# A change to a kernel

A Trainium2 kernel in Tile. Each change is traced through the code before it is run; then its result is given, and at the end why.

## The inputs

From the reference program:

~~~python
D_MODEL = 1024
BATCH = 1
SEQ = 128
DEPTH = 2
DEC_BATCH = 1
DEC_SEQ = 256
PAST_LEN = 128
GRID_W = 64
MIX_GROUP = D_MODEL // 4
NA_DH = 64
NA_HEADS = MIX_GROUP // NA_DH
NA_WIN_R = 8
NA_WIN_C = 16
NA_BAND = 2 * NA_WIN_C
S5_CH = MIX_GROUP
S5_GROUP = 16
S5_GROUPS = S5_CH // S5_GROUP
S5_N = 64
GQ_DH = 64
GQ_HEADS = MIX_GROUP // GQ_DH
GQ_KV = GQ_HEADS // 2
MLA_V = 64
MLA_HEADS = MIX_GROUP // MLA_V
MLA_NOPE = 64
MLA_ROPE = 32
MLA_QK = MLA_NOPE + MLA_ROPE
MLA_QLORA = (3 * D_MODEL) // 16
MLA_KVLORA = D_MODEL // 8
NA_IN = 3 * NA_HEADS * NA_DH
S5_IN = S5_CH
GQ_IN = (GQ_HEADS + 2 * GQ_KV) * GQ_DH
MLA_IN = MLA_QLORA + MLA_KVLORA + MLA_ROPE
D_IN = NA_IN + S5_IN + GQ_IN + MLA_IN
D_CAT = NA_HEADS * NA_DH + S5_CH + GQ_HEADS * GQ_DH + MLA_HEADS * MLA_V
D_FF = 128 * ((8 * D_MODEL // 3 + 127) // 128)
CONV_W = 3
Q_BLOCK = 128
ROPE_BASE = 10000.0
EPS = 1e-6
NEG = -1e30
DT_MIN = 1e-3
DT_MAX = 1e-1
kernel_name = 'hybrid_diffusion_prefix_trunk_step'
~~~

The reference program's inputs, by name, type and shape:

~~~text
x_prompt: float32 [1, 128, 1024]
x_sample: float32 [1, 256, 1024]
cache_na_k: float32 [1, 2, 4, 128, 64]
cache_na_v: float32 [1, 2, 4, 128, 64]
state_s5: float32 [1, 2, 2, 2, 16, 64]
cache_gqa_k: float32 [1, 2, 2, 128, 64]
cache_gqa_v: float32 [1, 2, 2, 128, 64]
cache_mla_ckv: float32 [1, 2, 128, 128]
cache_mla_krope: float32 [1, 2, 128, 32]
c: float32 [1, 1024]
c_ctx: float32 [1024]
norm1_g: float32 [2, 1024]
norm2_g: float32 [2, 1024]
ada_w: float32 [2, 1024, 6144]
ada_b: float32 [2, 6144]
w_in: float32 [2, 1024, 1888]
na_qn: float32 [2, 64]
na_kn: float32 [2, 64]
na_rpb: float32 [2, 4, 15, 31]
s5_lam_re: float32 [2, 2, 16, 64]
s5_lam_im: float32 [2, 2, 16, 64]
s5_log_dt: float32 [2, 2, 16]
s5_b_re: float32 [2, 2, 16, 64, 16]
s5_b_im: float32 [2, 2, 16, 64, 16]
s5_c_re: float32 [2, 2, 16, 16, 64]
s5_c_im: float32 [2, 2, 16, 16, 64]
s5_d: float32 [2, 256]
s5_w_glu: float32 [2, 256, 256]
s5_b_glu: float32 [2, 256]
gq_qn: float32 [2, 64]
gq_kn: float32 [2, 64]
mla_qa_g: float32 [2, 192]
mla_kva_g: float32 [2, 128]
mla_w_uq: float32 [2, 192, 384]
mla_w_ukv: float32 [2, 128, 512]
mla_qn: float32 [2, 96]
mla_kn: float32 [2, 96]
w_out: float32 [2, 1024, 1024]
ffn_w_up: float32 [2, 1024, 5632]
ffn_conv_w: float32 [2, 3, 5632]
ffn_conv_b: float32 [2, 5632]
ffn_w_down: float32 [2, 2816, 1024]
~~~

## The kernel

This version passes the check below. Parts that the changes do not touch are left out, as marked.

~~~python
import itertools
import math
from contextlib import ExitStack
import numpy as np
import concourse.bacc as bacc
import concourse.bass as bass
import concourse.tile as tile
from concourse import mybir
from concourse.bass_utils import run_bass_kernel_spmd
F32 = mybir.dt.float32
F32R = mybir.dt.float32r
I32 = mybir.dt.int32
AF = mybir.ActivationFunctionType
OP = mybir.AluOpType
AX = mybir.AxisListType
PSUM = bass.MemoryType.PSUM
L = 2
D = 1024
T = 384
TP = 128
NSEG = ((0, 128), (128, 384))
EPS = 1e-6
NEG = -1e30
NPAIR = 22
VPL = 8 + 8 + 48 + 10 + 2 + 176
NC = 51
PRI = 800
PRI2 = 3000
PRS = 1500
PP = 1
PRL = 1000
PRX = 3000
NI = 0
NX = 5
FA = (4, 3, 4, 3, 4, 3, 4, 3)
FB = (8, 8, 4)
FK = ((0, 0, 0, 0, 0, 0), (1, 1, 1, 2, 2, 2), (1, 1, 1, 2, 2, 2), (1, 1, 1, 2, 2, 2), (1, 1, 1, 2, 2, 2), (1, 1, 1, 2, 2, 2), (1, 1, 1, 2, 2, 2), (1, 1, 1, 2, 2, 2))
FX = (6, 4, 4, 2, 2, 2, 2, 2)
MG = 0
WK = (0, 0, 0)
NQ = 4
XT = ('sqz', 3, 512)
NW = 3
NU = 2
NZR = 1
NF = 13
WARM = 5
WAT = (0, 2, 4)
LAG = 2
LATE = 7
CM2 = 0
NA0 = 5
NAH = 9
NPT = 3
NRAW = 3
NADA = 3
NHI = 4
NLO = 4
NZY = 2
ST = (1, 1, 1, 2, 0)
LNP = ()
LOWP = 300
LOWA = 3000
SPEC = ['AATGTATAGGGTTTTGTATAGGGNGAGAANAGGNASNANNNASNAGAAASNGSATNSAANMGGNAGASQANSSQMQSAAAQMAMQAQMQMSAMAAAQASNQAAQQMQMAMAAAQSSSAQMMMMMAAAQMMAMAAAAM', 'SGAGAGSGASGAASNSGGSSGSNAGSAGAGNSSMNNANNGSNNGANSGQGNQASAMGAAQQGQNQQMNMQAQNMMQMAAAMAAQQQMAMQMAQAAAMMAM']
WIN_COLS = [
# ... lines 66 to 76 left out
CAT_ROWS = np.r_[np.arange(0, 512), np.arange(512, 576), np.arange(640, 704), np.arange(576, 640),
# ... lines 78 to 84 left out
    def rot(n):
        r = np.zeros((n, n), f)
        h, q = n // 2, n // 4
        for b in range(2):
            for i in range(q):
                r[b * h + i + q, b * h + i] = -1
                r[b * h + i, b * h + i + q] = 1
        return r
# ... lines 93 to 95 left out
    def ang(dim):
        def one(pos, d):
            half = d // 2
            inv = (f(10000.0) ** (-np.arange(half, dtype=f) / f(half))).astype(f)
            a = pos.astype(f)[:, None] * inv[None]
            return np.concatenate([a, a], -1)
        pos = np.arange(256)
        return np.concatenate([one(pos // 64, dim // 2), one(pos % 64, dim // 2)], -1).T
# ... lines 104 to 114 left out
def _prepare(a):
    f = np.float32
    a = {n: np.asarray(v) for n, v in a.items()}
    def pk(w):
        k, n = w.shape
        return w.reshape(k // 128, 128, n).transpose(1, 0, 2).reshape(128, -1)
    def col(v, p=128):
        return v.reshape(-1, p).T
# ... lines 123 to 177 left out
    r["rpb"] = a["na_rpb"][..., ::-1].reshape(L, 2, 2, 15, 31).transpose(0, 1, 3, 2, 4).reshape(-1)
    hT = lambda c: c.transpose(0, 2, 1)
    r["nakc"] = np.stack([hT(a["cache_na_k"][0, l]).reshape(2, 128, 128) for l in range(L)])
    r["navc"] = np.stack([a["cache_na_v"][0, l].transpose(1, 0, 2).reshape(128, 256) for l in range(L)])
# ... lines 182 to 193 left out
OUTS = {"yT": (128, 8, T), "nk": (L, 2, 128, 128), "nv": (L, 128, 256), "fs": (L, 128, 2, 16), "gk": (L, 128, 128),
        "gv": (L, 128, 128), "ckv": (L, 128, 128), "kr": (L, 32, 128)}
def _program(tc, I, O):
    nc = tc.nc
    es = ExitStack()
    V, A, G, PE, SY = nc.vector, nc.scalar, nc.gpsimd, nc.tensor, nc.sync
    cp = es.enter_context(tc.tile_pool(name="cp", bufs=1))
    wp = es.enter_context(tc.tile_pool(name="wp", bufs=1))
    ap = es.enter_context(tc.tile_pool(name="ap", bufs=1))
    kp = es.enter_context(tc.tile_pool(name="kp", bufs=1))
    ps = es.enter_context(tc.tile_pool(name="ps", bufs=1, space=PSUM))
    dr = es.enter_context(tc.tile_pool(name="dr", bufs=1, space=bass.MemoryType.DRAM))
    def pz():
        return ps.tile([128, 512], F32, name="pz", tag="z", bufs=2)
    def psc():
        return ps.tile([128, 512], F32, name="psc", tag="s", bufs=2)
    def pt():
        return ps.tile([128, 512], F32, name="ptr", tag="t", bufs=2)
    def po():
        return ps.tile([128, 512], F32, name="po", tag="o", bufs=1)
    def pa():
        return ps.tile([128, 512], F32, name="pa", tag="a", bufs=1)
    def adjacent(calls):
        calls[-1]()
        with tc.issue_after(nc.cur_bb.bb.instructions[-1]):
            for c in calls[:-1]:
                c()
    s5p = cp.tile([128, 5, 32], F32, name="s5p")
    A.dma_start(s5p, I["s5p"].rearrange("p (a b) -> p a b", a=5))
    csb = cp.tile([128, 8, 2], F32, name="csb")
    A.dma_start(csb, I["cT"].rearrange("p (k s) -> p k s", k=8))
    _, co = _constants()
    cst = cp.tile([128, int(co[-1])], F32, name="cst")
# ... lines 227 to 229 left out
    x = cp.tile([128, 8, T], F32, name="x")
    for h in range(4):
      with tc.high_priority(offset=2 * PRI2):
        SY.dma_start(x[:, 2 * h:2 * h + 2], I["xT"][:, 2 * T * h:2 * T * h + 2 * T].rearrange("p (k t) -> p k t", k=2))
    vec = cp.tile([128, L * VPL], F32, name="vec")
    A.dma_start(vec[:, :VPL], I["vec"][:, :VPL])
    eps = cp.tile([128, 1], F32, name="eps")
    V.memset(eps, EPS)
    def vcol(l, i, n=1):
        return vec[:, l * VPL + i:l * VPL + i + n]
    VO = dict(n1=0, n2=8, adab=16, naq=64, nak=65, gqq=66, gqk=67, qaA=68, qaX=69, kva=70, mqn=71, mkn=72, mk2=73,
              bglu=74, conv=76)
    def piece(src, n, tag="raw", eng=SY):
        raw = wp.tile([128, 1024], F32, name="raw", tag=tag, bufs=NRAW if tag == "raw" else NADA)
        eng.dma_start(raw[:, :n], src)
        return raw
    def split(raw, n):
        h = [split1(raw, a, min(a + 512, n)) for a in range(0, n, 512)]
        return [(lambda k, i=i: h[k // 4][i][:, 128 * (k % 4):128 * (k % 4) + 128]) for i in range(2)]
    def split1(raw, a, b):
        n = b - a
        hi = wp.tile([128, 512], F32R, name="hi", tag="hi", bufs=NHI)
        lo = wp.tile([128, 512], F32R, name="lo", tag="lo", bufs=NLO)
        with tc.high_priority(offset=PRI):
            A.activation(hi[:, :n], raw[:, a:b], AF.Copy)
            V.tensor_tensor(lo[:, :n], raw[:, a:b], hi[:, :n].bitcast(F32), op=OP.subtract)
        return hi, lo
    def wpiece(src, n):
        return split(piece(src, n), n)
    def mm3(out, wh, wl, xh, xl, start, stop):
        PE.matmul(out, wh, xh, start=start, stop=False)
        PE.matmul(out, wh, xl, start=False, stop=False)
        PE.matmul(out, wl, xh, start=False, stop=stop)
    def act_pair():
        hi = ap.tile([128, 386], F32R, name="ah", tag="ah", bufs=NAH)
        lo = ap.tile([128, 386], F32R, name="al", tag="al", bufs=NAH)
        return hi, lo
    cth = cp.tile([128, 8, 2], F32, name="cth")
    A.activation(cth, csb, AF.Tanh, scale=0.5)
    cw = cp.tile([128, 8, 32], F32, name="cw")
    V.memset(cw, 0.0)
    V.scalar_tensor_tensor(cth, cth, 1.0, csb, op0=OP.add, op1=OP.mult)
    V.tensor_scalar(cw[:, :, 0:2], cth, 0.5, None, op0=OP.mult)
    mods = [cp.tile([128, 48, 2], F32, name=f"mods{l}") for l in range(L)]
    def ada_steps(l, g):
# ... lines 275 to 284 left out
        ar = kp.tile([128, 512], F32, name="ar", tag="sqz", bufs=3)
# ... lines 286 to 293 left out
        V.tensor_tensor(o, i0, b, op=OP.add)
# ... lines 295 to 297 left out
    def step(n=1):
        for _ in range(n):
            if not ada_cur:
                if not ada_todo:
                    return
                ada_cur.append(ada_steps(*ada_todo[0]))
            next(ada_cur[0])
            left[0] -= 1
            if left[0] % 16 == 0:
                ada_cur.clear()
                ada_todo.pop(0)
    left = [80]
    def ada_until(l, g):
        while (l, g) in ada_todo:
            step()
    def tiny(shape, tag="tiny", bufs=10, dt=F32):
        return kp.tile([128] + list(shape), dt, name="ty", tag=f"{tag}{math.prod(shape)}", bufs=bufs)
    def rsqrt(src, scale, shape):
        xe = tiny(shape, "rs", 7)
        V.tensor_scalar(xe, src, scale, EPS, op0=OP.mult, op1=OP.add)
# ... lines 318 to 320 left out
        V.tensor_scalar(i, xe.bitcast(I32), 1, None, op0=OP.logical_shift_right)
# ... lines 322 to 324 left out
        for _ in range(3):
# ... lines 326 to 333 left out
    def prestat(st, k, xk, on_v=False):
        sq = kp.tile([128, T], F32, name="sq", tag="sq", bufs=5)
        with tc.high_priority(offset=PRI2):
            if on_v:
                V.tensor_tensor(sq, xk, xk, op=OP.mult)
            else:
                A.activation(sq, xk, AF.Square)
        sqs.append(sq)
        if k % 4 == 3:
            adjacent([lambda c=c, q=q: PE.matmul(st[32 * c:32 * c + 32, :T], W1[:, 32:64], q, start=k < 4, stop=k >= 4)
                      for c, q in enumerate(sqs)])
            sqs.clear()
    def inv_rms(st, between=lambda i: None):
        ste = kp.tile([128, T], F32, name="ste", tag="sq", bufs=5)
# ... lines 348 to 353 left out
        A.activation(ms, ms, AF.Sqrt, scale=1.0 / D, bias=eps)
# ... lines 355 to 362 left out
    def modulated(l, k, bc, Am, sh, pads):
        xn = kp.tile([128, XT[2]], F32, name="xn", tag=XT[0], bufs=XT[1])
        hi, lo = act_pair()
# ... lines 366 to 377 left out
    def gains(l, gofs, sc):
        Am = kp.tile([128, 8, 2], F32, name="Am", tag="Am", bufs=2)
        V.scalar_tensor_tensor(Am, mods[l][:, sc:sc + 8], 1.0,
                               vcol(l, gofs, 8)[:, :, None].to_broadcast([128, 8, 2]), op0=OP.add, op1=OP.mult)
        return Am
    def unscaled(pool, tag, bufs, l, k, Am, sh):
        hi, lo = [pool.tile([128, 386], F32R, name="u" + t, tag=t, bufs=bufs) for t in tag]
        s2 = mods[l][:, sh + k]
        A.activation(hi[:, T:], s2, AF.Copy)
        V.tensor_tensor(lo[:, T:], s2, hi[:, T:].bitcast(F32), op=OP.subtract)
        with tc.high_priority(offset=PRI2):
            for s, (a, b) in enumerate(NSEG):
                A.activation(hi[:, a:b], x[:, k, a:b], AF.Copy, scale=Am[:, k, s:s + 1])
            for s, (a, b) in enumerate(NSEG):
                V.scalar_tensor_tensor(lo[:, a:b], x[:, k, a:b], Am[:, k, s:s + 1], hi[:, a:b].bitcast(F32),
                                       op0=OP.mult, op1=OP.subtract)
        return hi, lo
    def scaled(out, z, bc, o1=0, o2=0):
        with tc.high_priority(offset=PRX):
            zb = tiny((2,))
            V.tensor_copy(zb, z[:, T:386])
            for o, (a, b) in zip((o1, o2), NSEG):
                V.tensor_tensor(out[:, a + o:b + o], z[:, a:b], bc[:, a:b], op=OP.mult)
            for s, (o, (a, b)) in enumerate(zip((o1, o2), NSEG)):
                A.activation(out[:, a + o:b + o], out[:, a + o:b + o], AF.Identity, bias=zb[:, s:s + 1])
        return out
    def lnorm(l, bc, Am, sh, pads):
        return [modulated(l, k, bc, Am[:, k], sh, pads) for k in range(8)]
    def residual(l, zp, d, gate):
        for s, (a, b) in enumerate(NSEG):
          with tc.high_priority(offset=PRI2):
            V.scalar_tensor_tensor(x[:, d, a:b], zp[:, a:b], mods[l][:, gate + d, s:s + 1], x[:, d, a:b],
                                   op0=OP.mult, op1=OP.add)
    lre, lim, ldt = s5p[:, 0], s5p[:, 1], s5p[:, 2]
    MAGIC = 12582912.0
    PF = [cp.tile([128, 10, 32], F32, name=f"PF{i}") for i in range(2)]
    PQ = [cp.tile([128, 32, 8], F32, name=f"PQ{i}") for i in range(2)]
    rho = cp.tile([128, 32], F32, name="rho")
    u8 = [cp.tile([128, 32], F32, name=f"u8{i}") for i in range(2)]
    f_ = [cp.tile([128, 32], F32, name=f"f{i}") for i in range(2)]
    def cmul_steps(out, a, b, shape, pool, negi=False, wd=640, V=V):
        n = math.prod(shape[1:])
        def tmp(i):
            t = pool.tile([128, wd], F32, name=f"cm{i}", tag=f"cm{i}", bufs=1)[:, :n]
            if len(shape) == 3:
                t = t.rearrange("p (a b) -> p a b", a=shape[1])
            elif len(shape) == 4:
                t = t.rearrange("p (a b c) -> p a b c", a=shape[1], b=shape[2])
            return t
        t1, t2 = tmp(0), tmp(1)
        V.tensor_tensor(t1, a[0], b[0], op=OP.mult); yield
        V.tensor_tensor(t2, a[1], b[1], op=OP.mult); yield
        V.tensor_tensor(out[0], t1, t2, op=OP.subtract); yield
        t1, t2 = tmp(0), tmp(1)
        V.tensor_tensor(t1, a[0], b[1], op=OP.mult); yield
        V.tensor_tensor(t2, a[1], b[0], op=OP.mult); yield
# ... lines 434 to 438 left out
    def cmul(*args, **kw):
        for _ in cmul_steps(*args, **kw):
            pass
    def par(*gens):
        gens = list(gens)
        while gens:
            for g in list(gens):
                if next(g, gens) is gens:
                    gens.remove(g)
                else:
                    yield
    def s5_params(qp, rest):
        def tt(dt=F32, n=iter(range(99))):
            return qp.tile([128, 32], dt, name=f"s5t{next(n)}")
# ... lines 453 to 465 left out
        def series(o, z2, first, ns):
            V.tensor_scalar(o, z2, 1 / math.factorial(first), None, op0=OP.mult); yield
            for n in ns:
                V.scalar_tensor_tensor(o, o, (-1) ** (n // 2 if n % 2 == 0 else (n - 1) // 2) / math.factorial(n), z2,
                                       op0=OP.add, op1=OP.mult); yield
        def dbl(E, c, s, c2, s2):
            q, t = tt(), tt()
            E.tensor_tensor(q, s, s, op=OP.mult); yield
            E.tensor_tensor(t, s, c, op=OP.mult); yield
            E.tensor_scalar(c2, q, -2.0, 1.0, op0=OP.mult, op1=OP.add); yield
            E.tensor_tensor(s2, t, t, op=OP.add); yield
        dt_, lrd, mag, th, kk, z2, sp, sn, cs, uc, us = [tt() for _ in range(11)]
        yield from exact_exp(ldt, dt_)
        def magnitude():
            V.tensor_tensor(lrd, lre, dt_, op=OP.mult); yield
            yield from exact_exp(lrd, mag)
# ... lines 482 to 497 left out
        def denominator():
            a = [tt() for _ in range(2)]
            V.tensor_tensor(a[0], lre, lre, op=OP.mult); yield
            V.tensor_tensor(a[1], lim, lim, op=OP.mult); yield
            V.tensor_tensor(a[0], a[0], a[1], op=OP.add); yield
            V.reciprocal(rden, a[0]); yield
        yield from par(magnitude(), angle(), denominator())
        P = [qp.tile([128, 9, 32], F32, name=f"P{i}") for i in range(2)]
        G.memset(P[0][:, 0], 1.0)
        G.memset(P[1][:, 0], 0.0)
        for i in range(2):
            G.memset(PF[i][0:64, 9], 0.0)
            G.memset(PF[i][64:128, 0], 0.0)
        def turn():
            c_, s_ = uc, us
            for _ in range(3):
                c2, s2 = tt(), tt()
                yield from dbl(G, c_, s_, c2, s2)
                c_, s_ = c2, s2
            G.tensor_copy(u8[0], c_)
            G.tensor_copy(u8[1][0:64], s_[0:64])
            G.tensor_scalar(u8[1][64:128], s_[64:128], -1.0, None, op0=OP.mult)
        for _ in turn():
# ... lines 521 to 538 left out
        def copies():
            for i, p in enumerate(P):
                A.activation(PQ[i][0:64], p[0:64, 0:8].rearrange("p t g -> p g t"), AF.Copy)
                yield
                A.activation(PQ[i][64:128], p[64:128, 7::-1].rearrange("p t g -> p g t"), AF.Copy)
                yield
                A.activation(PF[i][0:64, 0:9], p[0:64], AF.Copy)
                yield
                A.activation(PF[i][64:128, 1:10], p[64:128, ::-1], AF.Copy)
                yield
        rest.append(copies())
    SE = [dr.tile([128, 4, 1024], F32, name=f"se{l}") for l in range(L)]
    SF = [dr.tile([128, 4, 1024], F32, name=f"sf{l}") for l in range(L)]
    SW = [dr.tile([128, 4, 4 * 4 * NC], F32, name=f"sw{l}") for l in range(L)]
    SK = [dr.tile([16, 60, 4, 16], F32, name=f"sk{l}") for l in range(L)]
    HR = [cp.tile([128, 2, 16], F32, name=f"hr{l}") for l in range(L)]
    def s5_load(l, qp):
        bc = qp.tile([128, 2, 2, 16, 16], F32, name="s5bc")
        G.dma_start(bc[:, 0], I["s5b"][l].rearrange("p (r g c) -> p r g c", r=2, g=16))
        G.dma_start(bc[:, 1], I["s5c"][l].rearrange("p (r g c) -> p r g c", r=2, g=16))
        dd = qp.tile([128, 4, 16], F32, name="s5dd")
        G.dma_start(dd, I["s5d"][l].rearrange("p (b c) -> p b c", b=4))
        return bc, dd
    def s5_rot(l, w, w4, qp, cmp):
# ... lines 563 to 577 left out
        A.activation(w4[2], w[1], AF.Copy, scale=-1.0)
# ... lines 579 to 586 left out
        sel = qp.tile([128, 2, 16], F32, name="sel")
# ... lines 588 to 592 left out
        a = [qp.tile([128, 16], F32, name=f"a{i}") for i in range(4)]
# ... lines 594 to 600 left out
    def s5_tables(l, qp, cmp, bc, dd):
        lg = slice(16 * l, 16 * l + 16)
        bb = [qp.tile([128, 16, 32], F32, name=f"bb{i}") for i in range(2)]
# ... lines 604 to 607 left out
        KT = qp.tile([128, 4, 15, 16], F32, name="KT")
        for b in range(4):
            gs = slice(4 * b, 4 * b + 4)
            lgs = slice(16 * l + 4 * b, 16 * l + 4 * b + 4)
            eb = qp.tile([128, 2, 4, 8, 16], F32, name="eb", tag="eb", bufs=1)
# ... lines 613 to 615 left out
            for i in range(2):
                e = kp.tile([128, 512], F32, name="tbo", tag="sqz", bufs=3)
# ... lines 618 to 623 left out
            ca = qp.tile([128, 2, 4, 10, 16], F32, name="ca", tag="ca", bufs=1)
# ... lines 625 to 647 left out
    def s5_stream(l, st):
        with tc.tile_pool(name=f"sp{l}", bufs=1) as sp_:
            yield from s5_steps(l, st, sp_)
    def s5_steps(l, st, sp_):
        def table(src, n, tag, bufs):
            e = sp_.tile([128, n], F32, name="tb" + tag, tag="tb" + tag, bufs=bufs)
            G.dma_start(e, src)
            return e
        U = sp_.tile([128, 16, NC], F32, name="U")
# ... lines 657 to 659 left out
        for cu in range(2):
            Zg = sp_.tile([48, 8, 8, 16], F32, name="Zg", tag="ZY", bufs=NZY)
# ... lines 662 to 675 left out
        fin = sp_.tile([128, 2, 16], F32, name="fin")
        g2 = sp_.tile([128, 2, T], F32, name="g2")
        def states(b):
            gs = slice(4 * b, 4 * b + 4)
            E = table(SE[l][:, b], 1024, "ef", 2)
            W = table(SW[l][:, b], 16 * NC, "w", 1).rearrange("p (i g m) -> p i g m", i=4, g=4)
# ... lines 682 to 690 left out
            def tmp(n):
                return sp_.tile([128, 2, 4, NC], F32, name="m" + n, tag="m" + n, bufs=1)
# ... lines 693 to 709 left out
            S = sp_.tile([128, 2, 4, NC], F32, name="S", tag="S", bufs=2)
# ... lines 711 to 713 left out
            A.activation(fin[0:64, :, gs], S[0:64, :, :, 17], AF.Copy)
            A.activation(fin[64:128, :, gs], S[64:128, :, :, 0], AF.Copy)
            return S
        Ss = {}
        def outputs(b, Yc):
            S = Ss.pop(b)
            F = table(SF[l][:, b], 1024, "ef", 2)
            M = sp_.tile([128, 8, 4, 16], F32, name="M", tag="M", bufs=2)
            G.dma_start(M.rearrange("p i g c -> p (i g c)"),
                        bass.AP(tensor=SK[l].tensor, offset=SK[l].offset + b * 960,
                                ap=[[64, 8], [3840, 16], [1, 512]]))
            y = psc()
            for gp in range(2):
                for i in range(-1, 2):
                    for e in range(2):
                        g = 2 * gp + e
                        o = y[64 * e:64 * e + ny, 128 * gp:128 * gp + 128]
                        if i < 0:
                            PE.matmul(o, U[:, 4 * b + g, 1:NC - 1], M[:, :, g], start=True, stop=False)
                        else:
                            q = 4 * i + g
                            PE.matmul(o, S[:, i, g, 1:NC - 1], F[:, 128 * q:128 * q + 128], start=False, stop=i == 1)
# ... lines 736 to 739 left out
        def tail(cu, Yc):
# ... lines 741 to 743 left out
            y = sp_.tile([128, T], F32, name="yT", tag="yT", bufs=1)
# ... lines 745 to 748 left out
            a = sp_.tile([128, T], F32, name="ga", tag="ga", bufs=1)
            A.activation(a, y, AF.Square)
            V.scalar_tensor_tensor(a, a, 1 / 0.044715, y, op0=OP.add, op1=OP.mult)
            A.activation(a, a, AF.Tanh, scale=0.044715 * math.sqrt(2 / math.pi))
            V.scalar_tensor_tensor(g2[:, cu], a, 1.0, y, op0=OP.add, op1=OP.mult)
        Ss[0] = states(0)
        yield
        for cu in range(2):
            Yc = sp_.tile([ny, 8, 128], F32, name="Yc", tag="ZY", bufs=NZY)
# ... lines 758 to 765 left out
        G.dma_start(O["fs"][l], fin)
        st["s5"] = s5_glu(l, g2, sp_)
        yield
    def s5_glu(l, g2, sp_):
        wg = sp_.tile([128, 2, 256], F32, name="wglu", tag="tbef", bufs=2)
        SY.dma_start(wg, I["wglu"][l].rearrange("p (k c) -> p k c", k=2))
        hb = tiny((2,)); V.tensor_scalar(hb, vcol(l, VO["bglu"], 2), 0.5, None, op0=OP.mult)
        out = []
        for cu in range(2):
# ... lines 775 to 777 left out
            s = sp_.tile([128, T], F32, name="gs", tag="ga", bufs=1)
            A.activation(s, z[:, :T], AF.Tanh, scale=0.25, bias=hb[:, cu:cu + 1])
            V.scalar_tensor_tensor(s, s, 1.0, g2[:, cu], op0=OP.add, op1=OP.mult)
            hi, lo = act_pair()
            A.activation(hi[:, :T], s, AF.Copy, scale=0.25)
            V.scalar_tensor_tensor(lo[:, :T], s, 0.25, hi[:, :T].bitcast(F32), op0=OP.mult, op1=OP.subtract)
            out.append((hi, lo))
        return out
    def gemm(hi, lo, H, w, new=None):
        z = (new or pz)()
        for k in range(8):
            mm3(z[:, :w], hi(k), lo(k), H[k][0][:, :w], H[k][1][:, :w],
                k == 0, k == 7)
        return z
    def squares(z, rows=(0, 128), w=T):
        sq = kp.tile([128, w], F32, name="sq", tag="sq" if w == T else "sqz", bufs=5 if w == T else 3)
        with tc.high_priority(offset=PRI2):
            A.activation(sq[rows[0]:rows[1], :w], z[rows[0]:rows[1], :w], AF.Square)
        return sq
    def stats(items, w=T):
        n = 32 * len(items)
        st = pt()
        adjacent([lambda c=c, sq=sq, r=r, W=W: PE.matmul(st[32 * c:32 * c + 32, :w], W[r], sq[r, :w], start=True,
                                                         stop=True) for c, (sq, r, W) in enumerate(items)])
        return stat_tr(st, n, w)
    def stat_tr(st, n, w):
        ste = kp.tile([128, 512], F32, name="stz", tag="sqz", bufs=3)
        A.activation(ste[:n, :w], st[:n, :w], AF.Copy)
        tr = pt()
        nb = w // 128
        for b in range(nb):
            PE.transpose(tr[:, n * b:n * b + n], ste[:n, 128 * b:128 * b + 128], ident[:n, :n])
        return tr[:, :n * nb].rearrange("p (b c r) -> p b c r", b=nb, r=32)
    ALL, W1c, W2c = slice(0, 128), W1[:, 32:64], W2[:, 32:64]
    def softmax_unit(at, S, w, scale, bias, norm_act):
        P = at.tile([128, T], F32, name="P", tag="P", bufs=3)
        mx = tiny((1,))
        rs = tiny((1,))
        if bias is not None:
            V.scalar_tensor_tensor(P[:, :256].rearrange("p (r c) -> p r c", r=4),
                                   S[:, :256].rearrange("p (r c) -> p r c", r=4), scale, bias, op0=OP.mult, op1=OP.add)
            A.activation(P[:, 256:w], S[:, 256:w], AF.Copy, scale=scale)
            V.tensor_reduce(mx, P[:, :w], axis=AX.X, op=OP.max, negate=True)
            A.activation(P[:, :w], P[:, :w], AF.Exp, bias=mx, accum_out=rs)
        else:
            V.tensor_reduce(mx, S[:, :w], axis=AX.X, op=OP.max, negate=True)
            V.tensor_tensor(mx, mx, scale, op=OP.mult)
            A.activation(P[:, :w], S[:, :w], AF.Exp, bias=mx, scale=scale, accum_out=rs)
        V.reciprocal(rs, rs)
        if norm_act:
            A.activation(P[:, :w], P[:, :w], AF.Copy, scale=rs)
        else:
            V.tensor_scalar(P[:, :w], P[:, :w], rs, None, op0=OP.mult)
        return P
    def heads_stream(at, heads, res):
        PT = [at.tile([128, 7, 128], F32, name="PT", tag="PT", bufs=NPT) for _ in range(2)]
        P3 = [t[:, 1:7].rearrange("p (k q) c -> p k q c", k=3) for t in PT]
        def scores(b):
            w, keys = (T, (128, 512)) if b else (128, (0, 128))
            S = [psc(), psc()]
            adjacent([lambda j=j: PE.matmul(S[j][:, :w], heads[j][0](b), heads[j][1](*keys), start=True, stop=True)
                      for j in (1, 0)])
            return [softmax_unit(at, S[j], w, heads[j][3][b], heads[j][4][b - 1] if b and heads[j][4] else None, b == 1)
                    for j in range(2)]
        def turned(b, j, P):
            tr = pt()
            if b == 0:
                PE.transpose(tr[:, :128], P[:, :128], ident)
                V.tensor_copy(PT[j][:, 0], tr[:, :128])
                return
            for kb in range(3):
                PE.transpose(tr[:, 128 * kb:128 * kb + 128], P[:, 128 * kb:128 * kb + 128], ident)
            i_ = tr[:, :T].rearrange("p (k q) -> p k q", k=3)
            if b == 2:
                V.tensor_copy(P3[j][:, :, 1], i_)
            else:
                A.activation(P3[j][:, :, 0], i_, AF.Copy)
        P = scores(0)
        yield
        for j in range(2):
            turned(0, j, P[j])
        P = scores(1)
        yield
        turned(1, 0, P[0])
        yield
        turned(1, 1, P[1])
        P = scores(2)
        yield
        for j in range(2):
            turned(2, j, P[j])
        yield
        o = po()
        calls = []
        for kb in range(3):
            for j in range(2):
                calls.append(lambda kb=kb, j=j: PE.matmul(
                    o[64 * j:64 * j + 64, 128:T], heads[j][2](1 + kb),
                    P3[j][:, kb].rearrange("p q c -> p (q c)"), start=kb == 0, stop=kb == 2))
        for j in range(2):
            calls.append(lambda j=j: PE.matmul(o[64 * j:64 * j + 64, 0:128], heads[j][2](0), PT[j][:, 0],
                                               start=True, stop=True))
        adjacent(calls[:1] + calls[2:] + calls[1:2])
        hi, lo = act_pair()
        A.activation(hi[:, :T], o[:, :T], AF.Copy)
        V.tensor_tensor(lo[:, :T], o[:, :T], hi[:, :T].bitcast(F32), op=OP.subtract)
        res.append((hi, lo))
        yield
    def kbroadcast(at, rr):
        rb = at.tile([128, 3, 2, 64], F32, name="rb", tag="rp", bufs=1)
        V.tensor_copy(rb, rr[:, :, :, None].to_broadcast([128, 3, 2, 64]))
        bc = pt()
        for b in range(3):
            PE.transpose(bc[:, 128 * b:128 * b + 128], rb[:, b].rearrange("p a c -> p (a c)"), ident)
        return bc
    def rope(at, d, rmat, cosv, sinv, rows, n):
        rp = pt()
        w = 256 * n
        PE.matmul(rp[rows, :w], rmat, d, start=True, stop=True)
        t = at.tile([128, 512], F32, name="rp", tag="rp", bufs=1)
        rv = rp[rows, :w] if n == 1 else rp[rows, :w].rearrange("p (h c) -> p h c", h=n)
        tv = t[rows, :w] if n == 1 else t[rows, :w].rearrange("p (h c) -> p h c", h=n)
        V.tensor_tensor(tv, rv, sinv, op=OP.mult)
        V.tensor_tensor(d, d, cosv, op=OP.mult)
        V.tensor_tensor(d, d, tv, op=OP.add)
    def mixer_pools(l):
        stack = ExitStack()
        mp = stack.enter_context(tc.tile_pool(name=f"mp{l}", bufs=1))
        at = stack.enter_context(tc.tile_pool(name=f"at{l}", bufs=1))
        return stack, mp, at
    def mixer(l, H, stack, mp, at, spec, ready, bc, tables):
# ... lines 908 to 911 left out
        def evict(out, z, gain=None):
            with tc.high_priority(offset=PRI2):
                if gain is None:
                    A.activation(out, z, AF.Copy)
                else:
                    A.activation(out, z, AF.Copy, scale=gain)
        def qtile(name):
            return mp.tile([128, 2, T], F32, name=name, tag="q3", bufs=NQ)
        def get(n):
            while n not in st:
                next(streams["G"])
            return st[n]
        def gemm_stream():
# ... lines 925 to 935 left out
            nkT = mp.tile([128, 2, 512], F32, name="nkT", tag="k4", bufs=2)
            SY.dma_start(nkT[:, :, T:512], I["nakc"][l].rearrange("c p k -> p c k"))
            sq4 = []
            for i in range(2):
                z = ready.pop(0) if ready else gemm(*win(6 + i), H, T)
                if bc is not None and i < NW - 2:
                    z = scaled(kp.tile([128, 512], F32, name="zq", tag="sqz", bufs=3), z, bc)
# ... lines 943 to 952 left out
            nv = mp.tile([128, 4, 256], F32, name="nv", tag="v4", bufs=1)
# ... lines 954 to 970 left out
            XK = mp.tile([128, 512], F32, name="XK")
            kvin = mp.tile([128, 512], F32, name="kvin")
# ... lines 973 to 991 left out
            gkT = mp.tile([128, 512], F32, name="gkT")
# ... lines 993 to 1004 left out
            gv = mp.tile([128, 4, 128], F32, name="gv")
            SY.dma_start(gv[:, 3], I["gqvc"][l])
            z = gemm(*win(12), H, T)
            gvT = kp.tile([128, 512], F32, name="gvT", tag="sqz", bufs=3)
            evict(gvT[:, :T], z[:, :T])
            tr = pt()
            for b in range(3):
                PE.transpose(tr[:, 128 * b:128 * b + 128], gvT[:, 128 * b:128 * b + 128], ident)
            A.activation(gv[:, 0:3].rearrange("p b c -> p (b c)"), tr[:, :T], AF.Copy)
            G.dma_start(O["gv"][l], gv[:, 0])
            st["gv"] = gv
            yield
        def na_stream():
            nqT, nkT = st["nqT"], st["nkT"]
            rr = rsqrt(st["nsv"][:, :, :, 0:2], 1 / 64., (3, 4, 2))
            sq_ = tiny((3, 2, 2))
            V.tensor_scalar(sq_, rr[:, :, 0:2], 0.125, None, op0=OP.mult)
            for i in range(2):
                bc = kbroadcast(at, rr[:, :, 2 + i])
                V.tensor_tensor(nkT[:, i, :T], nkT[:, i, :T], bc[:, :T], op=OP.mult)
            G.dma_start(O["nk"][l].rearrange("c p k -> p c k"), nkT[:, :, 0:128])
            yield
            res = []
            for c in range(2):
                bias = at.tile([128, 2, 4, 2, 64], F32, name="bias", tag="bias", bufs=1)
                for rq in range(4):
                    SY.dma_start(bias[64 * (rq % 2):64 * (rq % 2) + 64, rq // 2].rearrange("p r h c -> p (r h) c"),
                                 bass.AP(tensor=I["rpb"].tensor, offset=l * 1860 + c * 930 + (7 - rq) * 62 - 48,
                                         ap=[[1, 64], [31, 8], [1, 64]]))
                b2 = bias.rearrange("p q r h c -> p (q r h) c")
                G.tensor_tensor(b2, b2, nadd[:, None].to_broadcast([128, 16, 64]), op=OP.add)
                hs = []
                for j in range(2):
                    h = 2 * c + j
                    r = slice(64 * j, 64 * j + 64)
                    hs.append((lambda b, r=r, c=c: nqT[r, c, 128 * b:128 * b + 128],
                               lambda a, b, r=r, c=c: nkT[r, c, a:b],
                               lambda b, h=h: get("nv")[:, b, 64 * h:64 * h + 64], [sq_[:, b, c, j:j + 1] for b in range(3)],
                               [bias[:, q, :, j, ::-1] for q in range(2)]))
                yield from heads_stream(at, hs, res)
            st["na"] = res
        def gq_stream():
            gqT, gkT = st["gqT"], st["gkT"]
            rg = rsqrt(st["svg"][:, :, :, 0:2], 1 / 64., (3, 3, 2))
            gs_ = tiny((3, 2, 2))
            V.tensor_scalar(gs_, rg[:, :, 0:2], 0.125, None, op0=OP.mult)
            bc = kbroadcast(at, rg[:, :, 2])
            V.tensor_tensor(gkT[:, :T], gkT[:, :T], bc[:, :T], op=OP.mult)
            G.dma_start(O["gk"][l], gkT[:, 0:128])
            yield
            rope(at, gkT[:, 128:T], RG, cosg, sing, ALL, 1)
            for i in range(2):
                rope(at, gqT[:, i, 128:T], RG, cosg, sing, ALL, 1)
            yield
            res = []
            for c in range(2):
                hs = []
                for j in range(2):
                    r = slice(64 * j, 64 * j + 64)
                    hs.append((lambda b, r=r, c=c: gqT[r, c, 128 * b:128 * b + 128], lambda a, b, r=r: gkT[r, a:b],
                               lambda b, j=j: get("gv")[:, b, 64 * j:64 * j + 64], [gs_[:, b, c, j:j + 1] for b in range(3)],
                               None))
                yield from heads_stream(at, hs, res)
            st["gq"] = res
        def mla_stream():
            cqg, XK, kvin = st["cqg"], st["XK"], st["kvin"]
            c3 = tiny((3, 3))
            V.tensor_copy(c3, st["svm"][:, :, :, 0])
            c2_ = tiny((3, 2))
            V.tensor_tensor(c2_[:, :, 0], c3[:, :, 0], c3[:, :, 1], op=OP.add)
            V.tensor_scalar(c2_[:, :, 0], c2_[:, :, 0], 128 / 192., None, op0=OP.mult)
# ... lines 1076 to 1083 left out
            if MG:
                get("gv")
            for _ in streams["N"]:
                pass
            wkv = piece(I["wukv"][l], 512)
            mk = [mp.tile([128, 2, 512], F32, name="mk", tag="k4", bufs=2) for _ in range(2)]
            items = []
            for c in range(2):
                z = pz()
                PE.matmul(z, wkv[:, 128 * c:128 * c + 128], kvin, start=True, stop=True)
                items.append(squares(z, (0, 128), 512))
                for j in range(2):
                    r = slice(64 * j, 64 * j + 64)
                    A.activation(mk[c][0:64, j], z[r], AF.Copy, scale=g_("mk2")[r])
            mv = mp.tile([128, 4, 256], F32, name="mv", tag="v4", bufs=1)
            for b in range(4):
                z = pz()
                PE.matmul(z[:, :256], kvin[:, 128 * b:128 * b + 128], wkv[:, 256:512], start=True, stop=True)
                A.activation(mv[:, b], z[:, :256], AF.Copy)
            sq = kp.tile([128, 512], F32, name="sqz", tag="sqz", bufs=3)
# ... lines 1104 to 1124 left out
            svq = stats(items2)
            m1 = tiny((3, 4))
            r1 = rc[:, :, 0:1].to_broadcast([128, 3, 4])
            V.tensor_tensor(m1, svq[:, :, :, 0], r1, op=OP.mult)
            V.tensor_tensor(m1, m1, r1, op=OP.mult)
            ms = rsqrt(m1, 1 / 96., (3, 4))
            ms_ = tiny((3, 4))
            V.scalar_tensor_tensor(ms_, ms, 96 ** -0.5, r1, op0=OP.mult, op1=OP.mult)
            yield
            V.tensor_scalar(XK[64:96], XK[64:96], g_("mkn")[64:96], None, op0=OP.mult)
            r_ = slice(64, 96)
            c2, s2 = cosm[r_], sinm[r_]
            rope(at, XK[r_, 128:T], RM[r_], c2, s2, r_, 1)
            yield
            for c in range(2):
                rope(at, mq[c][r_, :, 128:T], RM[r_], c2[:, None].to_broadcast([32, 2, 256]),
                     s2[:, None].to_broadcast([32, 2, 256]), r_, 2)
            yield
            for h in range(4):
# ... lines 1144 to 1150 left out
                if h % 2:
                    yield
            res = []
            for c in range(2):
                hs = []
                for j in range(2):
                    h = 2 * c + j
                    hs.append((lambda b, h=h: mq[h // 2][0:96, h % 2, 128 * b:128 * b + 128],
                               lambda a, b, h=h: mk[h // 2][0:96, h % 2, a:b],
                               lambda b, h=h: mv[:, b, 64 * h:64 * h + 64], [ms_[:, b, h:h + 1] for b in range(3)],
                               None))
                yield from heads_stream(at, hs, res)
            st["ml"] = res
        streams = dict(T=iter(tables), G=gemm_stream(), N=na_stream(), Q=gq_stream(), M=mla_stream(),
                       S=s5_stream(l, st))
        need = dict(S="uT", N="nqT", Q="gqT", M="kvin")
        for ch in spec:
            if ch == "A":
                step()
            else:
                if ch == "S":
                    for _ in streams["T"]:
                        pass
                if ch in need:
                    get(need[ch])
                next(streams[ch], None)
        for ch in "GSNQM":
            for _ in streams[ch]:
# ... lines 1179 to 1181 left out
    def ahead(wsrc, n, H, zs, sts):
        bc = None
        for c, z in enumerate(zs):
            hi, lo = wpiece(wsrc(c), n)
            for k in range(8):
                mm3(z[:, :386], hi(k), lo(k), H[k][0], H[k][1], k == 0, k == 7)
            if bc is None:
                with tc.high_priority(offset=PRL):
                    bc = kp.tile([128, T], F32, name="bc", tag="sq", bufs=5)
                    A.activation(bc, inv_rms(sts)[:, :T], AF.Copy)
        return bc
    def ffn(l, H, ready, bc, fp, last):
        ups = ExitStack()
        if True:
            for half in range(2):
                if half == 1 and not last:
                    with tc.high_priority(offset=-LOWP):
                        with tc.tile_pool(name="rp1", bufs=1) as qp:
                            w = [qp.tile([128, 16, NC], F32, name=f"rw{i}") for i in range(6)]
                            for _ in s5_rot(l + 1, w[:2], w[2:], qp, qp):
                                pass
                        with tc.tile_pool(name="qp1", bufs=1) as qp:
# ... lines 1204 to 1206 left out
                for i in range(11):
# ... lines 1208 to 1211 left out
                    for s in range(2):
                        if pi < NU:
                            z = fp.tile([128, 386], F32, name="zr", tag="zr", bufs=NZR)
# ... lines 1215 to 1220 left out
                        c = fp.tile([128, 386], F32, name="cv", tag="cv", bufs=4)
# ... lines 1222 to 1230 left out
                    af = fp.tile([128, T], F32, name="af", tag="af", bufs=2)
                    for s, (a, b) in enumerate(NSEG):
                        V.tensor_tensor(af[:, a:b], cv[0][:, a + s:b + s], cv[1][:, a + s:b + s], op=OP.mult)
                    hi = fp.tile([128, 386], F32R, name="fh", tag="fh", bufs=NF)
                    lo = fp.tile([128, 386], F32R, name="fl", tag="fl", bufs=NF)
# ... lines 1236 to 1238 left out
                if half == 1 and not last:
                    ada_until(l + 1, 0)
                    up = ups.enter_context(tc.tile_pool(name="un", bufs=1))
# ... lines 1242 to 1263 left out
    def first(up, steps, rest):
        steps = [steps]
        def fill(n):
            for _ in range(n):
                next(steps[0], None)
        warm = kp.tile([128, T], F32, name="warm", tag="sq", bufs=5)
        V.memset(warm, 0.0)
        wt = pt()
        for _ in range(WARM):
# ... lines 1273 to 1281 left out
        def load(k):
            aw.append([up.tile([128, 1024], F32, name="a0", tag="a0", bufs=NA0) for p in range(2)])
            for p in range(2):
                SY.dma_start(aw[k][p], I["ada0"][k, p])
            if k % 2 == 0:
                wr.append(piece(I["win0"][k // 2], 1024))
        def mod(k):
            c0 = 256 * (k % 2)
            for p in range(2):
                for c in range(4):
                    PE.matmul(acc[32 * c:32 * c + 32, c0:c0 + 256], cw[:, 4 * p + c],
                              aw[k][p][:, 256 * c:256 * c + 256], start=p == 0, stop=p == 1)
            ar = kp.tile([128, 512], F32, name="ar", tag="sqz", bufs=3)
            A.activation(ar[:, :256], acc[:, c0:c0 + 256], AF.Copy)
            return ar
        def norm(k, ar, xb):
# ... lines 1298 to 1311 left out
            xn = kp.tile([128, XT[2]], F32, name="xn", tag=XT[0], bufs=XT[1])
# ... lines 1313 to 1326 left out
        def products(k):
            wh, wl = W[k]
            for i, z in enumerate(zs):
                c = slice(128 * i, 128 * i + 128)
                mm3(z[:, :T], wh[:, c], wl[:, c], H[k][0][:, :T], H[k][1][:, :T], k == 0, k == 7)
# ... lines 1332 to 1334 left out
        def between(i):
            if i == 0:
                ars.append(mod(0))
            fill(FB[1 + i])
        bc = inv_rms(st, between)
        xb = []
        def over_rms(k):
            if k % 2 == 0:
                xb.append(pools[1].tile([128, 2, T], F32, name="xb", tag="q3", bufs=NQ))
            V.tensor_tensor(xb[k // 2][:, k % 2], x[:, k], bc[:, :T], op=OP.mult)
# ... lines 1345 to 1371 left out
    cmp = cms.enter_context(tc.tile_pool(name="cm0", bufs=1))
    def rot0():
        mp, at = pools[1:]
        w = [at.tile([128, 7, 128], F32, name="rw", tag="PT", bufs=NPT) for _ in range(2)]
        w4 = [mp.tile([128, 2, 512], F32, name="w4", tag="k4", bufs=2) for _ in range(2)]
        w4 += [mp.tile([128, 4, 256], F32, name="w4", tag="v4", bufs=1),
               at.tile([128, 2, 4, 2, 64], F32, name="w4", tag="bias", bufs=1)]
        v = []
        for t in w + w4:
            t = t.rearrange("p a b -> p (a b)") if len(t.shape) == 3 else t.rearrange("p q r h c -> p (q r h c)")
            v.append(t[:, :16 * NC].rearrange("p (g m) -> p g m", g=16))
        yield from s5_rot(0, v[:2], v[2:], cmp, cmp)
    with tc.tile_pool(name="up", bufs=1) as up, tc.tile_pool(name="pp", bufs=1) as qp:
# ... lines 1385 to 1390 left out
    def tables0():
        bcd = s5_load(0, cmp)
        with tc.tile_pool(name="qp0", bufs=1) as qp:
            yield from s5_tables(0, qp, cmp, *bcd)
        cms.close()
        yield
    bc = None
    for l in range(L):
        if l:
            H = lnorm(l, bc, Am, 0, False)
# ... lines 1401 to 1403 left out
        with tc.tile_pool(name=f"fp{l}", bufs=1) as fp:
# ... lines 1405 to 1414 left out
            H = lnorm(l, bc, Am, 24, True)
            ready, bc, Am = ffn(l, H, ready, bc, fp, l + 1 == L)
    es.close()
def kernel(**inputs):
    arrays = _prepare(inputs)
    nc = bacc.Bacc("TRN2", target_bir_lowering=False, num_devices=1)
    I = {n: nc.dram_tensor(n, v.shape, F32, kind="ExternalInput").ap() for n, v in arrays.items()}
    O = {n: nc.dram_tensor(n, s, F32, kind="ExternalOutput").ap() for n, s in OUTS.items()}
    with tile.TileContext(nc) as tc:
        _program(tc, I, O)
    r = run_bass_kernel_spmd(nc, [arrays], core_ids=[0]).results[0]
    return _finish(r)
def _finish(r):
    y = np.asarray(r["yT"]).transpose(2, 1, 0).reshape(T, D)
    c = np.ascontiguousarray
    nk = np.asarray(r["nk"]).reshape(L, 4, 64, 128).transpose(0, 1, 3, 2)[None]
    nv = np.asarray(r["nv"]).reshape(L, 128, 4, 64).transpose(0, 2, 1, 3)[None]
    fs = np.asarray(r["fs"]).reshape(L, 2, 64, 2, 16).transpose(0, 1, 3, 4, 2)[None]
    gk = np.asarray(r["gk"]).reshape(L, 2, 64, 128).transpose(0, 1, 3, 2)[None]
    gv = np.asarray(r["gv"]).reshape(L, 128, 2, 64).transpose(0, 2, 1, 3)[None]
    ckv = np.asarray(r["ckv"]).transpose(0, 2, 1)[None]
    kr = np.asarray(r["kr"]).transpose(0, 2, 1)[None]
    return (c(y[None, :TP]), c(y[None, TP:]), c(nk), c(nv), c(fs), c(gk), c(gv), c(ckv), c(kr))
~~~

## The check

Each version is built for the chip and then run in the instruction-level simulator with its race detector on. The run must end, and the outputs must be finite and agree with the reference within bounds. A version can fail by a data race, a semaphore race, a deadlock, NaN or inf, wrong values, a read of memory that it has not written, or a refusal by the build. The simulator fills memory that was never written with NaN and refuses most reads of bytes that still belong to an earlier tile. Tile gives a tile its slot at its first write; tiles of one tag take their slots in the order in which the code first writes them, while other ready work may be reordered; a deadlock over slots is found when the kernel is built.

## Change 1, to the kernel above

~~~diff
--- before.py
+++ after.py
@@ -205,8 +205,10 @@
     dr = es.enter_context(tc.tile_pool(name="dr", bufs=1, space=bass.MemoryType.DRAM))
     def pz():
         return ps.tile([128, 512], F32, name="pz", tag="z", bufs=2)
+    pair = ps.tile([128, 2, 512], F32, name="psc")
+    turn = itertools.cycle((0, 1))
     def psc():
-        return ps.tile([128, 512], F32, name="psc", tag="s", bufs=2)
+        return pair[:, next(turn)]
     def pt():
         return ps.tile([128, 512], F32, name="ptr", tag="t", bufs=2)
     def po():
@@ -809,36 +811,40 @@
             PE.transpose(tr[:, n * b:n * b + n], ste[:n, 128 * b:128 * b + 128], ident[:n, :n])
         return tr[:, :n * nb].rearrange("p (b c r) -> p b c r", b=nb, r=32)
     ALL, W1c, W2c = slice(0, 128), W1[:, 32:64], W2[:, 32:64]
-    def softmax_unit(at, S, w, scale, bias, norm_act):
-        P = at.tile([128, T], F32, name="P", tag="P", bufs=3)
-        mx = tiny((1,))
-        rs = tiny((1,))
-        if bias is not None:
-            V.scalar_tensor_tensor(P[:, :256].rearrange("p (r c) -> p r c", r=4),
-                                   S[:, :256].rearrange("p (r c) -> p r c", r=4), scale, bias, op0=OP.mult, op1=OP.add)
-            A.activation(P[:, 256:w], S[:, 256:w], AF.Copy, scale=scale)
-            V.tensor_reduce(mx, P[:, :w], axis=AX.X, op=OP.max, negate=True)
-            A.activation(P[:, :w], P[:, :w], AF.Exp, bias=mx, accum_out=rs)
+    def softmax_pair(at, w, scale, bias, norm_act):
+        P = [at.tile([128, T], F32, name="P", tag="P", bufs=3) for _ in range(2)]
+        mx = tiny((2,))
+        rs = tiny((2,))
+        if bias[0] is not None:
+            for j in range(2):
+                s4 = pair[:, j, :256].rearrange("p (r c) -> p r c", r=4)
+                V.scalar_tensor_tensor(P[j][:, :256].rearrange("p (r c) -> p r c", r=4), s4, scale[:, j:j + 1], bias[j],
+                                       op0=OP.mult, op1=OP.add)
+                A.activation(P[j][:, 256:w], pair[:, j, 256:w], AF.Copy, scale=scale[:, j:j + 1])
+                V.tensor_reduce(mx[:, j:j + 1], P[j][:, :w], axis=AX.X, op=OP.max, negate=True)
+                A.activation(P[j][:, :w], P[j][:, :w], AF.Exp, bias=mx[:, j:j + 1], accum_out=rs[:, j:j + 1])
         else:
-            V.tensor_reduce(mx, S[:, :w], axis=AX.X, op=OP.max, negate=True)
+            V.tensor_reduce(mx, pair[:, :, :w], axis=AX.X, op=OP.max, negate=True)
             V.tensor_tensor(mx, mx, scale, op=OP.mult)
-            A.activation(P[:, :w], S[:, :w], AF.Exp, bias=mx, scale=scale, accum_out=rs)
+            for j in range(2):
+                A.activation(P[j][:, :w], pair[:, j, :w], AF.Exp, bias=mx[:, j:j + 1], scale=scale[:, j:j + 1],
+                             accum_out=rs[:, j:j + 1])
         V.reciprocal(rs, rs)
-        if norm_act:
-            A.activation(P[:, :w], P[:, :w], AF.Copy, scale=rs)
-        else:
-            V.tensor_scalar(P[:, :w], P[:, :w], rs, None, op0=OP.mult)
+        for j in range(2):
+            if norm_act:
+                A.activation(P[j][:, :w], P[j][:, :w], AF.Copy, scale=rs[:, j:j + 1])
+            else:
+                V.tensor_scalar(P[j][:, :w], P[j][:, :w], rs[:, j:j + 1], None, op0=OP.mult)
         return P
-    def heads_stream(at, heads, res):
+    def heads_stream(at, heads, scales, res):
         PT = [at.tile([128, 7, 128], F32, name="PT", tag="PT", bufs=NPT) for _ in range(2)]
         P3 = [t[:, 1:7].rearrange("p (k q) c -> p k q c", k=3) for t in PT]
         def scores(b):
             w, keys = (T, (128, 512)) if b else (128, (0, 128))
-            S = [psc(), psc()]
-            adjacent([lambda j=j: PE.matmul(S[j][:, :w], heads[j][0](b), heads[j][1](*keys), start=True, stop=True)
-                      for j in (1, 0)])
-            return [softmax_unit(at, S[j], w, heads[j][3][b], heads[j][4][b - 1] if b and heads[j][4] else None, b == 1)
-                    for j in range(2)]
+            adjacent([lambda j=j: PE.matmul(pair[:, j, :w], heads[j][0](b), heads[j][1](*keys), start=True, stop=True)
+                      for j in range(2)])
+            bias = [h[3][b - 1] if b and h[3] else None for h in heads]
+            return softmax_pair(at, w, scales[b], bias, b == 1)
         def turned(b, j, P):
             tr = pt()
             if b == 0:
@@ -1039,9 +1045,8 @@
                     r = slice(64 * j, 64 * j + 64)
                     hs.append((lambda b, r=r, c=c: nqT[r, c, 128 * b:128 * b + 128],
                                lambda a, b, r=r, c=c: nkT[r, c, a:b],
-                               lambda b, h=h: get("nv")[:, b, 64 * h:64 * h + 64], [sq_[:, b, c, j:j + 1] for b in range(3)],
-                               [bias[:, q, :, j, ::-1] for q in range(2)]))
-                yield from heads_stream(at, hs, res)
+                               lambda b, h=h: get("nv")[:, b, 64 * h:64 * h + 64], [bias[:, q, :, j, ::-1] for q in range(2)]))
+                yield from heads_stream(at, hs, [sq_[:, b, c] for b in range(3)], res)
             st["na"] = res
         def gq_stream():
             gqT, gkT = st["gqT"], st["gkT"]
@@ -1062,9 +1067,8 @@
                 for j in range(2):
                     r = slice(64 * j, 64 * j + 64)
                     hs.append((lambda b, r=r, c=c: gqT[r, c, 128 * b:128 * b + 128], lambda a, b, r=r: gkT[r, a:b],
-                               lambda b, j=j: get("gv")[:, b, 64 * j:64 * j + 64], [gs_[:, b, c, j:j + 1] for b in range(3)],
-                               None))
-                yield from heads_stream(at, hs, res)
+                               lambda b, j=j: get("gv")[:, b, 64 * j:64 * j + 64], None))
+                yield from heads_stream(at, hs, [gs_[:, b, c] for b in range(3)], res)
             st["gq"] = res
         def mla_stream():
             cqg, XK, kvin = st["cqg"], st["XK"], st["kvin"]
@@ -1157,9 +1161,8 @@
                     h = 2 * c + j
                     hs.append((lambda b, h=h: mq[h // 2][0:96, h % 2, 128 * b:128 * b + 128],
                                lambda a, b, h=h: mk[h // 2][0:96, h % 2, a:b],
-                               lambda b, h=h: mv[:, b, 64 * h:64 * h + 64], [ms_[:, b, h:h + 1] for b in range(3)],
-                               None))
-                yield from heads_stream(at, hs, res)
+                               lambda b, h=h: mv[:, b, 64 * h:64 * h + 64], None))
+                yield from heads_stream(at, hs, [ms_[:, b, 2 * c:2 * c + 2] for b in range(3)], res)
             st["ml"] = res
         streams = dict(T=iter(tables), G=gemm_stream(), N=na_stream(), Q=gq_stream(), M=mla_stream(),
                        S=s5_stream(l, st))
~~~

### Trace

1. The hunks in order.
- Hunk 1: the tag "s" tiles (bufs=2, one bank each) become one permanent PSUM tile `pair` of shape [128, 2, 512] fp32. `psc()` returns its halves in turn.
- Hunk 2: `softmax_unit` becomes `softmax_pair`. It takes two "P" tiles at once, `mx` and `rs` become `tiny((2,))`, one reduce reads both halves, and one reciprocal serves both heads. `scores` writes `pair[:, j, :w]` directly, the call list changes from `(1, 0)` to `range(2)`, and the bias index moves from 4 to 3.
- Hunks 3 to 5: the scales leave the head tuples and arrive as `scales[b]`, shape [128, 2], for NA, GQ and MLA.

2. PSUM space. Before: z 2, s 2, t 2, o 1, a 1, which is 8 banks. `pair` is 2 × 512 × 4 = 4096 bytes per partition, two banks, so the total is 2 + 2 + 2 + 1 + 1 = 8. Half j starts at byte 2048·j. Each score matmul writes 128 or 384 columns, inside one bank.

3. Indices and operands. `sq_[:, b, c]` and `gs_[:, b, c]` are [128, 2], and column j equals the old `[:, b, c, j:j + 1]`. `ms_[:, b, 2 * c:2 * c + 2]` column j is head h = 2c + j. The tuple now has four entries, so `h[3]` is the bias list or None. For b = 0, `b and h[3]` is false, so the bias is None. For b = 1 and 2 in NA it is `h[3][0]` and `h[3][1]`. The reduce over `pair[:, :, :w]` steps 512 elements along the same partition and gives [128, 2]. It has one PSUM input and an SBUF output. `V.tensor_tensor(mx, mx, scale)` is [128, 2] by [128, 2], both from partition 0. Both columns of `rs` are written by the two `accum_out` activations before `V.reciprocal(rs, rs)`.

4. Are the two score matmuls still in different banks? In NA and GQ, head 0 reads partitions 0:64 and head 1 reads 64:128, so they are different row tiles. The Trainium skill, "PSUM — Partial Sum Buffer", states that different row tiles must not write one bank at the same time. Head j writes `pair[:, j]`, which is bank j of the tile, so no bank is shared. `adjacent` now traces j = 1 first and puts j = 0 behind it, the reverse of the earlier order. Each matmul has `start=True, stop=True` in its own bank, so the order changes no value.

5. Can interleaved streams overwrite `pair` before it is read? `scores(b)` holds no `yield`. It writes both halves and traces every read of them in `softmax_pair` before it returns. The next writer, from any stream, comes later in program order and is a write after read on the same tile, which Tile tracks. In `outputs`, `y = psc()` is followed by its matmuls, each region opened with `start=True`. The reads of `y` are in left-out lines of `outputs`, as are any other callers of `psc()`; nothing is assumed about them. No printed line holds a `psc()` result across a yield.

6. Slots of tag "P", `bufs=3`, run by hand. Name the tiles in write order. `scores(0)` gives a0 and a1. `turned(0, j, P[j])` reads both before `scores(1)` is traced. `scores(1)` gives b0 and b1. Then `turned(1, 0, P[0])`, a yield, `turned(1, 1, P[1])`, and `scores(2)` gives c0 and c1. Within one stream at most two tiles are waiting for readers traced later than the next allocation. With a single stream the three slots suffice.

7. The tag is shared, because NA, GQ and MLA all pass the same pool `at`. What happens when a stream has yielded right after `scores` and a second stream calls `scores`? The first holds two tiles, A0 and A1, whose `turned` readers are traced later. The second needs B0 and B1, four tiles for three slots. B1 gets a slot only when a P tile is released.
- Before the change, `softmax_unit` finished B0 alone, with its own `rs`. B1 waited for A0 or B0 to be transposed, and neither release needed B1.
- After the change, `V.reciprocal(rs, rs)` needs B1's Exp, so B0 cannot be normalised or released before B1 has a slot. B1 now depends on the release of A0 or A1 alone.

8. Can A0 still be released while B1 waits? `turned` needs A0 normalised, which depends only on the first stream's own work, a "t" bank, and a "PT" slot. It does not touch `pair`. Other ready work may be reordered, so these transposes can run ahead of B1. The "t" tiles are first written in code order, and those traced between the two points could belong to the second stream's `turned` only if it resumed first. "PT" has NPT = 3 slots and each `heads_stream` takes two, first written in `turned(0, ...)` and released after the `po()` matmuls. Two overlapping streams need four, so overlap is the risk.

9. Do the streams overlap? Counting letters needs only printed yields. NA has 1 + 2 × 7 = 15 yields and GQ has 2 + 14 = 16. In `SPEC[0]` the N letters number 13 up to `...AQASNQ`, while six Q letters precede that last N. So Q enters `heads_stream` at its third letter while N is inside c = 1. N letters 9 to 15 are c = 1: letter 9 traces `scores(0)`, letter 10 `turned(0)` and `scores(1)`. The order near the overlap is N10 (`SAANM`), N11 (`GGN`), Q1, N12 (`QAN`), Q2, M, Q3. N12 traces `turned(1, 1)` and `scores(2)`, so N holds c0 and c1. Q3 traces `scores(0)`, taking B0 and B1. The first M traced no further than its first yield, which is left out or at `ms_`; the loop `for _ in streams["N"]: pass` lies in that stream, before the `ms_` yield.

10. That loop corrects step 9. By the M between Q2 and Q3, the second M letter, `mla_stream` has either drained N at the first M or reaches it now, unless two yields in lines 1076 to 1083 precede it. The same question stands for Q against M. In `SPEC[1]` the Q letters run `Q G N Q ... QQ G Q N QQ M N M Q A Q N MM Q M AAA M AA QQQ M ...`. Q3 and Q4 are adjacent, and N letters fall between Q5 and later Q letters. Counting N in `SPEC[1]` gives 10 before the first Q, 11 before Q2, then N12 after Q5. N11 traced `turned(1, 0)` of c = 1, so N holds only b1 when Q3 takes B0 and B1: three tiles, which fits. Q4 traces `turned(0, 0)` and `turned(0, 1)`, needing two PT slots while N holds two of three. Q's PT[1] waits for N's `po()` matmuls (N14), and B1 stays held until then.

11. Follow that. Q4 also traces `scores(1)`, giving C0 and C1. N's b1 is released by `turned(1, 1)`, and B0 by Q's `turned(0, 0)`, so C0 and C1 get slots. Live tiles: B1, C0, C1. Q5's `turned(1, 0)` writes Q's PT[0], which exists, so C0 is released. N12's `scores(2)` needs D0 and D1. D0 takes C0's slot. D1 needs B1 or C1 released, and both need Q's PT[1], which waits for N's `po()` matmuls. Those need `turned(2, j)` of D0 and D1. Previously D0 completed alone, was transposed and freed its slot for D1. Now D0's normalisation waits on the reciprocal, which waits on D1's Exp, which waits on a slot. The cycle closes.

12. Weighing. Space, operands, banks and indices close in steps 2 to 5. Step 11 gives a slot cycle in layer 1 from printed lines, holding on every schedule unless an earlier M letter drained N through a left-out path; `SPEC[1]` has M letters before Q3, and whether they pass the drain loop depends on left-out yields. If N was drained, Q and M overlap under the same coupling. The forecast is a deadlock over "P" and "PT" slots, found when the kernel is built.

Verdict before the run: it deadlocks (chance of passing: 30 in 100).

### Result

The version deadlocked.

~~~text
DeadlockException: Deadlock detected!
Tile hi_3187 (needed by I-3189, InstActivation from kernel.py::256) is waiting for a slot of tag 'hi' (without tag= or offset=, a tile's tag is its name) of pool 'wp' (bufs=4); all of that tag's slots are held by hi_3093, hi_3097, hi_3140, hi_3144.
Tile raw_3330 (needed by I-3331, InstDMACopy from kernel.py::246) is waiting for a slot of tag 'raw' (without tag= or offset=, a tile's tag is its name) of pool 'wp' (bufs=3); all of that tag's slots are held by raw_3185, raw_3232, raw_3283.
Tile pz_3101 (needed by I-3102, InstMatmult from kernel.py::262) is waiting for a slot of tag 'z' of pool 'ps' (bufs=2); all of that tag's slots are held by pz_2861, pz_2871.
Tile P_2776 (needed by I-2782, InstActivation from kernel.py::830) is waiting for a slot of tag 'P' (without tag= or offset=, a tile's tag is its name) of pool 'at0' (bufs=3); all of that tag's slots are held by P_2760, P_2761, P_2775.
Tile pa_8612 (needed by I-8615, InstMatmult from kernel.py::282) is waiting for a slot of tag 'a' of pool 'ps' (bufs=1); all of that tag's slots are held by pa_7092.
Tile raw_8645 (needed by I-8646, InstDMACopy from kernel.py::246) is waiting for a slot of tag 'ada' of pool 'wp' (bufs=3); all of that tag's slots are held by raw_8613, raw_8619, raw_8639.
If the tiles on a line above must be live at the same time, raise bufs= for their tag or give some of them another tag.
  line 1426, in kernel: with tile.TileContext(nc) as tc:
~~~

## Trying a fix

Step 7 found it, here in layer 0: `at0` holds P_2760, P_2761 and P_2775; P_2776, for I-2782, has no slot. P_2775's normalisation waits on the shared `V.reciprocal(rs, rs)`, hence P_2776's Exp. The repair tried here is to let each head normalise before its partner's Exp, without extra SBUF.

~~~diff
--- before.py
+++ after.py
@@ -816,6 +816,9 @@
         mx = tiny((2,))
         rs = tiny((2,))
-        if bias[0] is not None:
-            for j in range(2):
+        if bias[0] is None:
+            V.tensor_reduce(mx, pair[:, :, :w], axis=AX.X, op=OP.max, negate=True)
+            V.tensor_tensor(mx, mx, scale, op=OP.mult)
+        for j in range(2):
+            if bias[0] is not None:
                 s4 = pair[:, j, :256].rearrange("p (r c) -> p r c", r=4)
                 V.scalar_tensor_tensor(P[j][:, :256].rearrange("p (r c) -> p r c", r=4), s4, scale[:, j:j + 1], bias[j],
@@ -824,12 +827,8 @@
                 V.tensor_reduce(mx[:, j:j + 1], P[j][:, :w], axis=AX.X, op=OP.max, negate=True)
                 A.activation(P[j][:, :w], P[j][:, :w], AF.Exp, bias=mx[:, j:j + 1], accum_out=rs[:, j:j + 1])
-        else:
-            V.tensor_reduce(mx, pair[:, :, :w], axis=AX.X, op=OP.max, negate=True)
-            V.tensor_tensor(mx, mx, scale, op=OP.mult)
-            for j in range(2):
+            else:
                 A.activation(P[j][:, :w], pair[:, j, :w], AF.Exp, bias=mx[:, j:j + 1], scale=scale[:, j:j + 1],
                              accum_out=rs[:, j:j + 1])
-        V.reciprocal(rs, rs)
-        for j in range(2):
+            V.reciprocal(rs[:, j:j + 1], rs[:, j:j + 1])
             if norm_act:
                 A.activation(P[j][:, :w], P[j][:, :w], AF.Copy, scale=rs[:, j:j + 1])
~~~

Head 0 now runs Exp, reciprocal and scaling before anything of head 1 that needs a "P" slot, so its transpose can free a slot for P_2776, as before the change. The permanent `pair` and joint reduce stay. No memory is added. The remaining risk is `pair`: with fixed halves, a `psc()` caller may wait on the half still held by a head without a slot, where the old tag offered the other bank. A pass is more likely than not. Chance of passing: 74 in 100.

The patched version passed the check.

The pass confirms that the shared `V.reciprocal(rs, rs)` closed the cycle; which streams overlapped it does not show, and the patched version was not run on a chip. The patch cures the fault for the check and gives up only the joint reciprocal. The cause's "each head" is too wide: only the first head needs to be normalised before its partner's Exp. The `pair` risk remains untested for any other `SPEC`.

## Why change 1 failed

The check states that tiles of one tag are first written in code order. A slot is freed only after its tile's last access, read or write. With `bufs=3`, one stream's waiting pair leaves one slot, so the next pair's first tile has to finish alone wherever the waiting pair cannot be released first. `softmax_unit`, with its own `rs` per head, allowed that. Likely GQ held the first pair and MLA's `turned(0, 0)` was traced ahead of GQ's transposes, so its "t" tile, waiting on the shared reciprocal, blocked theirs. Which letter of MLA traces what depends on left-out lines.

On a chip. The build stops while the instructions are being ordered, so no program exists and nothing reaches a chip.

The trace in hindsight. The cycle named was wrong: layer 1 through "PT", whereas the message shows `at0` and no "PT" wait. Step 7's coupling was right, but step 12 rested the forecast on step 11. Step 8 named the case that likely struck, the second stream resuming first, and did not follow it.

Step 9: "1 + 2 × 7 = 15" is false; `heads_stream` yields six times, giving NA 13, GQ 14. "number 13" and "six Q" are 14 and eight. "N10 (`SAANM`)" is N11, and "N11 (`GGN`)" is N12. "9 to 15 are c = 1" is 8 to 13, with `scores(0)` at letter 8 and `turned(0)` and `scores(1)` at letter 9. "N12 traces `turned(1, 1)` and `scores(2)`, so N holds c0 and c1" is false: that letter (`QAN`) is N13, and by it the `po()` matmuls are traced, so N holds no "P" tile at Q3.

Step 10: "N11 traced `turned(1, 0)`" is false; N11 traces `turned(1, 1)` and `scores(2)`. An undrained N would therefore hold two tiles at Q3, not "only b1", and "three tiles, which fits" would be four. "(N14)" is N13.

Step 11: "N12's `scores(2)`" is false; N12 traces `turned(2, j)`. The patched version keeps `NPT = 3` without deadlock.

Steps 10 to 12 rested on left-out `mla_stream` yields; step 12's fallback, Q against M, likely holds.

To carry over. When a change makes two tiles of one tag finish together through a shared instruction, count the yields of each interleaved stream exactly and check that `bufs` covers the pair plus the tiles another stream still holds; if it does not, the held tiles must be releasable without the new pair, or the new pair's first tile must be able to finish alone. Follow the code order of the other tags that the releasing instructions write.
